# A change to a kernel

A Trainium2 kernel in raw Bass. Each change is traced through the code before it is run; then its result is given, and at the end why.

## The inputs

From the reference program:

~~~python
D_MODEL = 2048
BATCH = 1
SEQ = 256
DEPTH = 1
N_MEM = 256
D_MIX = D_MODEL
D_DELTA = D_MIX // 2
D_CONV = D_MIX - D_DELTA
DN_HEADS = 8
DN_HEAD_DIM = D_DELTA // DN_HEADS
DN_CONV_W = 4
DN_CHUNK = 64
CF_CONV_W = 31
XA_HEADS = 4
XA_HEAD_DIM = D_MODEL // XA_HEADS
D_FF = 4 * D_MODEL
EPS = 1e-6
D_IN = 4 * D_DELTA + 2 * DN_HEADS + 2 * D_CONV
GRID_W = 64
CTX_LEN = 256
MLA_HEADS = 8
MLA_NOPE = 128
MLA_ROPE = 64
MLA_V = 128
MLA_Q_RANK = 512
MLA_KV_RANK = 512
MLA_SCALE = (MLA_NOPE + MLA_ROPE) ** -0.5
ROPE_BASE = 10000.0
NA_HEADS = 4
NA_HEAD_DIM = 128
NA_KH = 8
NA_KW = 16
NA_SCALE = NA_HEAD_DIM ** -0.5
FN_GROUPS = 4
FN_CH = 128
MLA_WIDTH = MLA_HEADS * MLA_V
NA_WIDTH = NA_HEADS * NA_HEAD_DIM
FN_WIDTH = FN_GROUPS * FN_CH
MIX_WIDTH = MLA_WIDTH + NA_WIDTH + FN_WIDTH
IN_SPLITS = (MLA_Q_RANK, MLA_KV_RANK, MLA_ROPE, NA_WIDTH, NA_WIDTH, NA_WIDTH, FN_WIDTH)
IN_COLS = sum(IN_SPLITS)
D_FF_2 = 5632
CONV_W = 3
Q_BLOCK = 128
_drawn_inputs = setup_inputs
def setup_inputs(seed=0):
    out = dict(first_inputs(seed))
    for name, value in second_inputs(seed + 1).items():
        if name != "x":
            out[name + "_2"] = value
    return out
def setup_inputs(seed=0):
    import zlib
    import numpy as np
    out = dict(_drawn_inputs(seed))
    spreads = {}
    factors = {'norm_mix_g': 3.246,
     'dn_norm_g': 6.69,
     'cf_dw_b': 3.19,
     'cf_ln_g': 5.701,
     'cf_ln_b': 6.518,
     'norm_xa_g': 8.0,
     'norm_mem_g': 8.0,
     'norm_mlp_g': 3.243,
     'g_attn_2': 8.0,
     'g_ffn_2': 4.246,
     'g_q_2': 8.0,
     'g_kv_2': 8.0,
     'na_rpb_2': 8.0,
     'conv_b_2': 4.895,
     'g_final_2': 2.783}
    for name, (base, spread) in spreads.items():
        noise = np.random.default_rng([zlib.crc32(name.encode()), seed]).standard_normal(out[name].shape)
        drawn = base * np.exp(spread * noise) if base else spread * noise
        out[name] = __import__('jax').numpy.asarray(drawn.astype(out[name].dtype))
    for name, factor in factors.items():
        out[name] = (out[name] * factor).astype(out[name].dtype)
    return out
~~~

## The kernel

This version passes the check below. Parts that the changes do not touch are left out, as marked.

~~~python
import numpy as np
from contextlib import ExitStack
import concourse.bass as bass
from concourse import mybir
from concourse.alu_op_type import AluOpType as ALU
F32 = mybir.dt.float32
F32R = mybir.dt.float32r
ACT = mybir.ActivationFunctionType
AX = mybir.AxisListType
ds = bass.ds
P = 128
D = 2048
T = 256
DC = D // P
# ... lines 15 to 19 left out
XA_CH = DC // XA_H
# ... lines 21 to 30 left out
SLOT = 1024
RAW_N, SPL_N, MOD_N = 8, 4, 2
NCOL = 256
LAG = 3
class Phase:
    def __init__(self, name, nblocks, chunks, per_body=2, per_slot=4, ncol=NCOL, flip=False, mod=0):
        self.name, self.nblocks, self.chunks, self.flip, self.mod = name, nblocks, chunks, flip, mod
        self.K, self.per_slot, self.ncol = per_body, per_slot, ncol
        self.iters = nblocks // per_body
        self.slots_per_block = -(-chunks // per_slot)
        self.S = self.slots_per_block * per_body
        self.slots = self.slots_per_block * nblocks
FF1_ROUNDS = 4
FF2_ROUNDS = (16, 16, 12)
def phases():
# ... lines 46 to 56 stand in the diff
            out += [Phase("cq", 2, DC), Phase("naq", 2, DC), Phase("fn", 2, DC)]
        out += [Phase("kr_" + who, 1, DC, per_body=1, per_slot=8, ncol=P)]
    for who in ("c", "x"):
        out += [Phase("kn_" + who, 4, LC, per_body=4), Phase("v_" + who, 4, LC, per_body=4, flip=True)]
    out += [Phase("qn", 4, LC, per_body=4), Phase("qr", 2, LC, per_body=2)]
    out += [Phase("wout2", 8, DC)]
    for r, n in enumerate(FF2_ROUNDS):
# ... lines 64 to 91 stand in the diff
        out[name] = (at, at + n)
        at += n
    return out, at
PV, N_PV = columns([
    ("norm_mix", DC), ("norm_mem", DC), ("norm_xa", DC), ("norm_mlp", DC), ("norm_final", DC),
    ("g_attn", DC), ("g_ffn", DC), ("g_final", DC), ("g_q", LC), ("g_kv", LC), ("dn_norm", 1),
    ("cf_b", 8), ("ln_g", 8), ("ln_b", 8), ("dn_conv", 24 * DN_TAPS), ("cf_conv", 8 * CF_TAPS),
    ("ff_conv", 88 * 3), ("ff_b", 88), ("b_mod", 96), ("c", DC), ("c_ctx", DC), ("a_log", 8), ("dt", 8),
])
CM, N_CM = columns([
    ("levels", 7 * P), ("upper", P), ("below", P), ("w_ba", DC * 16)])
# ... lines 103 to 106 left out
def build(nc, x_t, mem_t, ctx_t, stream, mods, pvec, eye, cmix, catt, na_bias, na_mask, out_t):
    es = ExitStack()
    with es:
        def sb(name, shape, dt=F32, stack=None):
            return (stack or es).enter_context(nc.sbuf_tensor(name, shape, dt))
        def sem(name):
            return es.enter_context(nc.semaphore(name))
        raw = sb("raw", [P, RAW_N, SLOT])
        whi = sb("whi", [P, SPL_N, SLOT], F32R)
        wlo = sb("wlo", [P, SPL_N, SLOT], F32R)
        act = sb("act", [P, 2, DC, T], F32R)
        h = sb("h", [P, DC, T])
        tmp = sb("tmp", [P, DC, T])
# ... lines 120 to 124 left out
        modt = sb("modt", [P, P])
        msum = sb("msum", [P, 2, MOD_BODIES * 4])
# ... lines 127 to 129 left out
        with ExitStack() as first:
            modraw = sb("modraw", [P, MOD_N, SLOT], stack=first)
            modacc = sb("modacc", [P, 2, MOD_COL], stack=first)
            with ExitStack() as mixer:
                qkvT = sb("qkvT", [P, 24, T], stack=mixer)
                zT = sb("zT", [P, 8, T], stack=mixer)
                cin = sb("cin", [P, 8, T + CF_TAPS - 1], stack=mixer)
            with ExitStack() as cross:
                memK = sb("memK", [P, DC, T], stack=cross)
                memV = sb("memV", [P, TT, D], stack=cross)
            with ExitStack() as mlp:
                hid = sb("hid", [P, 2, DC, T], F32R, stack=mlp)
        with ExitStack() as second:
            cq = sb("cq", [P, LC, T], stack=second)
            ckv = sb("ckv", [P, 2, LC, T], stack=second)
            kr = sb("kr", [P, 2, T], stack=second)
            with ExitStack() as local:
                naK = sb("naK", [P, NA_H, 2, T], stack=local)
                naV = sb("naV", [P, 2, TT, NA_H * P], stack=local)
                naQ = sb("naQ", [P, NA_H, T], stack=local)
                fT = sb("fT", [P, FN_G, T], stack=local)
                bias = sb("bias", [P, NA_H, TT, T], stack=local)
                mask = sb("mask", [P, TT, T], stack=local)
            with ExitStack() as latent:
                kN = sb("kN", [P, MLA_H, 2, T], stack=latent)
                mlaV = sb("mlaV", [P, 2, TT, MLA_H * P], stack=latent)
                qR = sb("qR", [P, MLA_H // 2, T], stack=latent)
# ... lines 157 to 175 left out
        def par(name, k=0, n=1):
            return pv[:, PV[name][0] + k:PV[name][0] + k + n] if isinstance(k, int) else pv[:, ds(k + PV[name][0], n)]
        def cc(table, name):
            return cz[:, table[name][0]:table[name][1]]
        raw_in = [sem(f"raw_in{k}") for k in range(RAW_N)]
        mod_in = [sem(f"mod_in{k}") for k in range(MOD_N)]
        mod_used = sem("mod_used")
# ... lines 183 to 226 left out
        class Counts:
            def __init__(self, eng):
                self.eng, self.base = eng, {}
            def at(self, s, n):
                v = n + self.base.get(s.name, 0)
                if not isinstance(v, int) or v > 0:
# ... lines 233 to 235 left out
        class Chain:
# ... lines 237 to 249 left out
            def end(self, iters):
                assert self.n == self.mark, (self.n, self.mark)
                self.n, self.i, self.per = self.n + self.per * (iters - 1), 0, 0
        block = es.enter_context(nc.Block())
        def over(eng, ph, slot_of, evac_fn, chain, links, extra=None):
            ends = [(k + 1) * ph.slots_per_block - 1 + LAG for k in range(ph.K)]
            order = list(PH.values())
            n = order.index(ph)
            slot_fn = slot_of(ph)
            def body(i, first, done):
                for j in range(ph.S):
                    if j >= done:
                        slot_fn(i, j)
                    if extra:
                        extra(i, j)
                    for k, t in enumerate(ends):
                        if t == j:
                            evac_fn(i * ph.K + k, (ph.block0 + k) % 2, k)
                        elif t - ph.S == j and not first:
                            evac_fn((i - 1) * ph.K + k, (ph.block0 + k) % 2, k)
            body(0, True, min(PRE, ph.S) if n else 0)
            if ph.iters > 1:
                with eng.Fori(1, ph.iters) as i:
                    chain.loop(i, links)
                    body(i, False, 0)
                chain.end(ph.iters)
            after = order[n + 1] if n + 1 < len(order) else None
            for j in range(LAG):
                if after and j < min(PRE, after.S):
                    slot_of(after)(0, j)
                for k, t in enumerate(ends):
                    if t - ph.S == j:
                        evac_fn((ph.iters - 1) * ph.K + k, (ph.block0 + k) % 2, k)
        @block.sync
        def _(sp):
            def load(body, j):
                sp.wait_ge(split_done, body * RAW_N + (j + 1))
                sp.dma_start(raw[:, j, :], stream[ds(body * RAW_N + j, 1), :, :].rearrange("a p n -> (a p) n")
                             ).then_inc(raw_in[j], 16)
            def load_mod(body, q):
                sp.wait_ge(mod_used, body * 4 + (q + 1))
                sp.dma_start(modraw[:, q % MOD_N, :], mods[ds(body * 4 + q, 1), :, :].rearrange("a p n -> (a p) n")
                             ).then_inc(mod_in[q % MOD_N], 16)
            def bodies(first, last, mod=False):
                with sp.Fori(first, last) as b:
                    for j in range(RAW_N):
                        load(b, j)
                        if mod and j % 2:
                            load_mod(b - first, j // 2)
            for q in range(4):
# ... lines 300 to 307 stand in the diff
            sp.dma_start(out_t, tmp[:, :, :]).then_inc(stored, 16)
            sp.wait_ge(stored, 16)
        @block.gpsimd
        def _(pool):
            pool.dma_start(ones[:, :], eye[:, P:2 * P]).then_inc(ones_in, 16)
# ... lines 313 to 323 left out
        C_SILU, GAIN_X, GAIN_C, GAIN_F, SM, ROOT, H_ROOT, L2, ON = 0, 32, 48, 64, 96, 104, 110, 128, 176
# ... lines 325 to 334 left out
        def step(table, ch, name):
            return sum(len(table[k]) for k in range(ch)) + table[ch].index(name) + 1
# ... lines 337 to 343 left out
        def _(pe):
            c = Counts(pe)
            def phase(ph, src, c0=0, after=None):
                def body(i):
                    for k in range(ph.K):
                        b = bank[(ph.block0 + k) % 2]
                        pe.wait_ge(block_free, i * ph.K + (ph.block0 + k + 1))
                        for sl in range(ph.slots_per_block):
                            j = k * ph.slots_per_block + sl
                            pe.wait_ge(split_done, i * ph.S + (ph.slot0 + j + 1 + RAW_N))
                            if after and k == 0:
                                c.at(after[0], after[1] + (sl + 1) * after[2])
                            buf = (ph.slot0 + j) % SPL_N
                            for ci in range(ph.per_slot):
                                kc = sl * ph.per_slot + ci
                                for hf in range(ph.ncol // P if not ph.flip else TT):
                                    for n, (wx, ax) in enumerate(((whi, 0), (whi, 1), (wlo, 0))):
                                        if ph.flip:
                                            lhs = src[:, ax, c0 + kc, hf * P:(hf + 1) * P]
                                            rhs = wx[:, buf, ci * NCOL:(ci + 1) * NCOL]
                                        else:
                                            lhs = wx[:, buf, ci * ph.ncol + hf * P:ci * ph.ncol + (hf + 1) * P]
                                            rhs = src[:, ax, c0 + kc, :]
                                        mm = pe.matmul(b[:, hf * T:(hf + 1) * T], lhs, rhs,
                                                       start=(kc == 0 and hf == 0 and n == 0),
                                                       stop=(kc == ph.chunks - 1 and n == 2), skip_group_check=True)
                            mm.then_inc(slot_used, 1)
                            if ph.mod and j == MOD_OUT_AT:
                                mod_matmuls(ph, i)
                if ph.iters > 1:
                    with pe.Fori(0, ph.iters) as i:
                        body(i)
                else:
# ... lines 377 to 383 stand in the diff
                                       ones[:, 0:1], start=True, stop=True, skip_group_check=True)
                mm.then_inc(mod_out, 1)
            def row_sums(out, src, tok, start, stop):
                return pe.matmul(out, src[:, tok], ones[:, 0:1], start=start, stop=stop, skip_group_check=True)
            def over_features(out, col, n, start=True):
# ... lines 389 to 396 left out
            def norm(chunks=DC, first=False):
# ... lines 398 to 419 left out
            def phase_in(name):
                phase(PH[name], act, after=(act_ready, 0, 1))
                c.end(act_ready, DC // 4)
# ... lines 423 to 426 left out
            for q in range(DC // 4):
                c.at(normed, q + 1)
                for k in range(4 * q, 4 * q + 4):
                    for mt in range(TT):
                        mm = pe.matmul(bank[4][:, 16 * mt:16 * mt + 16], tmp[:, k, mt * P:(mt + 1) * P],
                                       cc(CM, "w_ba")[:, 16 * k:16 * k + 16], start=(k == 0 and mt == 0), stop=(k == DC - 1),
# ... lines 433 to 707 left out
        def _(sc):
            c = Counts(sc)
            chain = Chain(sc, act_step)
            def slot(ph):
                def f(i, j):
                    at = ph.slot0 + j
                    sc.wait_ge(raw_in[at % RAW_N], i * (16 * (ph.S // RAW_N)) + 16 * (at // RAW_N + 1))
                    sc.wait_ge(slot_used, i * ph.S + (at + 1))
                    sc.activation(whi[:, at % SPL_N, :], raw[:, at % RAW_N, :], ACT.Copy).then_inc(hi_done, 1)
# ... lines 717 to 753 left out
            def relu2(ph):
# ... lines 755 to 782 left out
            def phase(name, evac, links=0, extra=None):
                over(sc, PH[name], slot, evac(PH[name]), chain, links, extra)
# ... lines 785 to 809 left out
            sc.activation(small[:, C_SILU:C_SILU + 2 * DC], pv[:, PV["c"][0]:PV["c_ctx"][1]], ACT.Silu).then_inc(mod_ready, 1)
            phase("glu", glu)
            phase("qkv", conv4, PH["qkv"].K)
# ... lines 813 to 818 left out
            sc.activation(gt[:, EA, 0:8], par("a_log", 0, 8), ACT.Exp)
            chain(sc.activation(row(LN1), row(A1), ACT.Abs))
            chain(sc.activation(row(LN1), row(LN1), ACT.Exp, scale=-1.0))
# ... lines 822 to 824 left out
            sc.wait_ge(act_step, chain.n)
# ... lines 826 to 839 left out
            for q in range(2):
                c.at(cf_dve, 4 + q)
                for k in range(4 * q, 4 * q + 4):
                    ins = sc.activation(tmp[:, 8 + k, :], tmp[:, k, :], ACT.Silu, bias=par("ln_b", k))
                chain(ins)
# ... lines 845 to 890 left out
            for q in range(2):
                sc.activation(tmp[:, 4 * q:4 * q + 4, :], qkvT[:, 16 + 4 * q:20 + 4 * q, :], ACT.Square).then_inc(on_act, 1)
            c.at(on_dve, 1)
            sc.activation(small[:, ON:ON + 16], small[:, ON:ON + 16], ACT.Sqrt).then_inc(on_act, 1)
            for p in range(4):
# ... lines 896 to 908 stand in the diff
                return f
            phase("wout", squared, 0, memory_squares)
            before("memk")
            norm(None)
            phase("memk", to(memK), 0, h_sqrt(6))
            phase("memv", to(memV, flip=True))
            before("wq")
            norm(None, rooted=True)
            phase("wq", to(tmp))
# ... lines 918 to 947 left out
                c.end(probs_t, len(units))
                c.end(heads, len(units) // 2)
            before("wo")
            attention("cross")
            phase("wo", squared)
# ... lines 953 to 959 stand in the diff
            sc.wait_ge(ctx_in, 16)
            norm(context, shift=96, beside=h_sqrt(0))
            def h_squares(i, j):
                if 1 <= j <= 4:
# ... lines 964 to 967 left out
            phase("nav_c", to(naV[:, 1, :, :], flip=True))
# ... lines 969 to 972 left out
            phase("nav_x", to(naV[:, 0, :, :], flip=True))
# ... lines 974 to 999 left out
            phase("v_c", to(mlaV[:, 1, :, :], flip=True))
# ... lines 1001 to 1003 left out
            phase("v_x", to(mlaV[:, 0, :, :], flip=True))
# ... lines 1005 to 1018 left out
        def _(ve):
            c = Counts(ve)
            chain = Chain(ve, dve_step)
            ve.memset(cin[:, :, 0:CF_TAPS - 1], 0.0).then_inc(split_done, RAW_N)
# ... lines 1023 to 1025 left out
            mod_mark = {}
            def mod_store(n, both):
                ve.wait_ge(mod_out, n)
                return ve.tensor_copy(msum[:, 0:both, ds(n * 4 - 4, 4)], bank[2][:, 0:4 * both].rearrange("p (a b) -> p a b", a=both))
            def mod_chunk(ph, i, k):
# ... lines 1031 to 1049 stand in the diff
                        ins = ve.tensor_scalar(acc, wt, col, None, ALU.mult)
                    else:
                        ins = ve.scalar_tensor_tensor(acc, wt, col, acc, ALU.mult, ALU.add)
                if k % 2:
                    ins.then_inc(mod_used, 1)
                else:
                    chain.tick(ins)
                    mod_mark[k] = chain.now()
            def slot(ph):
                def f(i, j):
                    at = ph.slot0 + j
                    ks = MOD_AT[j] if ph.mod and j < len(MOD_AT) else ()
                    for k in ks[:1]:
                        mod_chunk(ph, i, k)
                    ve.wait_ge(hi_done, i * ph.S + (at + 1))
                    ve.tensor_tensor(wlo[:, at % SPL_N, :], raw[:, at % RAW_N, :], whi[:, at % SPL_N, :].bitcast(F32),
# ... lines 1066 to 1073 left out
            def conv4(ph):
                def f(n, b, k):
                    c.at(ev_a, n + 1)
                    for j in range(1, DN_TAPS):
                        for hf in range(2):
                            o = ev[:, 0, hf * T + j:(hf + 1) * T]
                            ins = ve.scalar_tensor_tensor(o, b2(b)[:, hf, 0:T - j], conv4_w[:, 8 * k + 4 * hf + 3 - j:8 * k + 4 * hf + 4 - j], o,
                                                          ALU.mult, ALU.add)
                            if j == DN_TAPS - 1 and hf:
                                ins.then_inc(block_free, 1)
                            else:
                                ins.then_inc(dve_step, 1)
                                chain.n += 1
                        if j < DN_TAPS - 1:
                            ve.wait_ge(dve_step, chain.i * chain.per + chain.n)
# ... lines 1089 to 1095 left out
            def resid(gate=None, squares=False):
                def make(ph):
                    def f(n, b, k):
                        onto(n, b)
                        if squares and not (isinstance(n, int) and n == 0):
                            c.at(res_sq, n)
                            chain(ve.tensor_tensor(stat[:, 1, :], stat[:, 1, :], ev[:, (k - 1) % 2, :], ALU.add))
                    def onto(n, b):
                        done(ph, n)
                        if gate is None:
                            ve.tensor_tensor(h[:, ds(n * 2, 2), :], b2(b), h[:, ds(n * 2, 2), :], ALU.add).then_inc(block_free, 1)
                        else:
                            for hf in range(2):
                                o = h[:, ds(n * 2 + hf, 1), :]
                                ins = ve.scalar_tensor_tensor(o, b2(b)[:, hf:hf + 1, :], modt[:, ds(n * 2 + (gate + hf), 1)], o,
                                                              ALU.mult, ALU.add)
# ... lines 1112 to 1114 left out
            def relu2(ph):
# ... lines 1116 to 1121 left out
            def gated(first):
                def make(ph):
                    def f(n, b, k):
                        c.at(ev_a, n * 2 + 1)
                        for j, so, do in ((0, slice(0, T - 1), slice(1, T)), (2, slice(1, T), slice(0, T - 1))):
                            for hf in range(2):
                                o = ev[:, 0, hf * T + do.start:hf * T + do.stop]
                                ins = ve.scalar_tensor_tensor(o, b2(b)[:, hf, so], par("ff_conv", n * 6 + (6 * first + 3 * hf + j)), o,
                                                              ALU.mult, ALU.add)
                                if j == 2 and hf:
                                    ins.then_inc(block_free, 1)
                                else:
                                    ins.then_inc(dve_step, 1)
                                    chain.n += 1
                            if j == 0:
                                ve.wait_ge(dve_step, chain.i * chain.per + chain.n)
                        c.at(ev_a, n * 2 + 2)
                        chain(ve.tensor_tensor(ev[:, 1, T:2 * T], ev[:, 1, 0:T], ev[:, 0, T:2 * T], ALU.mult))
                        t = ev[:, 1:2, T:2 * T]
                        chain(ve.tensor_copy(hid[:, 0, ds(n, 1), :], t))
                        ve.tensor_tensor(hid[:, 1, ds(n, 1), :], t, hid[:, 0, ds(n, 1), :].bitcast(F32), ALU.subtract).then_inc(ev_v, 1)
                    return f
# ... lines 1144 to 1150 stand in the diff
                phase(name, resid(gate, True), ph.K, extra)
                c.at(res_sq, ph.nblocks)
                ve.tensor_tensor(stat[:, 1, :], stat[:, 1, :], ev[:, 1, :], ALU.add).then_inc(res_sum, 1)
# ... lines 1154 to 1163 stand in the diff
                        c.end(h_std, 1)
                return f
            def norm(src, gain, chunks=DC, c0=0, shift=None, into=None, ahead=False, scaled=False, b=3):
                if not ahead and not scaled:
                    c.at(sums, 1)
                    ve.tensor_scalar(small[:, ROOT:ROOT + TT], bank[b][:, 0:TT], 1.0 / (chunks * P), EPS, ALU.mult, ALU.add).then_inc(var, 1)
# ... lines 1170 to 1179 left out
                def lower(q):
# ... lines 1181 to 1185 left out
                    else:
                        for k in range(4 * q, 4 * q + 4):
                            ins = ve.scalar_tensor_tensor(act[:, 1, k, :], tmp[:, k, :], modt[:, shift + k:shift + k + 1],
                                                          act[:, 0, k, :].bitcast(F32), ALU.add, ALU.subtract)
# ... lines 1190 to 1202 left out
            def g(name):
                return lambda k: par(name, k)
# ... lines 1205 to 1211 left out
            def conv31(ph, i0, stage=False):
                def f(i, j):
                    if stage and j == LAG:
                        chain(ve.tensor_copy(conv4_w, par("dn_conv", i * 8 * ph.K, 8 * ph.K)))
                    chunk = i + i0
                    if isinstance(chunk, int) and chunk < 0:
                        if j == ph.S - 1:
                            c.at(gate_pe, 1)
                        return
                    if j == 0:
                        ve.wait_ge(block_free, chunk + (FREE + 1))
                        ve.tensor_copy(conv_x.rearrange("p (a b) -> p a b", a=1), cin[:, ds(chunk, 1), :])
                        ve.tensor_copy(conv_w[:, 0:CF_TAPS], par("cf_conv", chunk * CF_TAPS, CF_TAPS))
                        chain(ve.tensor_copy(conv_w[:, CF_TAPS:], par("cf_b", chunk)))
                    for t in range(j * CF_TAPS // ph.S, (j + 1) * CF_TAPS // ph.S):
# ... lines 1227 to 1229 left out
                        if t == 0:
                            ins = ve.tensor_scalar(acc, x_, w, conv_w[:, CF_TAPS:], ALU.mult, ALU.add)
                        elif t == 1:
                            ins = ve.tensor_scalar(acc, x_, w, None, ALU.mult)
                        else:
                            ins = ve.scalar_tensor_tensor(acc, x_, w, acc, ALU.mult, ALU.add)
                        chain.tick(ins)
                        conv_mark[t] = chain.now()
                    if j == ph.S - 1:
                        ve.wait_ge(dve_step, conv_mark[CF_TAPS - 1])
                        chain(ve.tensor_tensor(tmp[:, ds(chunk, 1), :], modacc[:, 0:1, 0:T], modacc[:, 1:2, 0:T], ALU.add))
                return f
            CONV_LINKS = 1 + CF_TAPS + 1
            before_qkv = PH["glu"].iters - 1
            phase("glu", glu, CONV_LINKS, conv31(PH["glu"], -1))
            c.end(ev_a, 8)
            phase("qkv", conv4, PH["qkv"].K * 5 + 1 + CONV_LINKS, conv31(PH["qkv"], before_qkv, stage=True))
            c.end(ev_a, 12)
            phase("z", nothing, CONV_LINKS, conv31(PH["z"], before_qkv + PH["qkv"].iters))
# ... lines 1249 to 1267 left out
            ve.tensor_scalar(small[:, L2 + 32:L2 + 34], bank[4][:, 32:34], 1.0 / D_CONV, EPS, ALU.mult, ALU.add).then_inc(l2_dve, 1)
# ... lines 1269 to 1277 left out
            for q in range(2):
                for k in range(4 * q, 4 * q + 4):
                    ins = ve.scalar_tensor_tensor(tmp[:, k, :], tmp[:, k, :], par("ln_g", k), bank[2][:, 0:T], ALU.mult, ALU.mult)
# ... lines 1281 to 1290 left out
            for ch in CHUNKS:
# ... lines 1292 to 1298 left out
                for hg in GROUPS:
# ... lines 1300 to 1303 left out
                    ve.tensor_tensor(DT[hg], bk(hg, 0), every(cc(CM, "below")), ALU.add).then_inc(dl_dve[hg], 1)
# ... lines 1305 to 1343 left out
            ve.tensor_scalar(small[:, ON:ON + 16], bank[4][:, 0:16], 1.0 / P, EPS, ALU.mult, ALU.add).then_inc(on_dve, 1)
            c.at(on_act, 2 + 1)
            ve.reciprocal(small[:, ON:ON + 16], small[:, ON:ON + 16]).then_inc(on_dve, 1)
            for p in range(5):
                if p < 4:
                    c.at(on_pe, p + 2)
                    o = qkvT[:, 16 + 2 * p:18 + 2 * p, :]
                    chain(ve.scalar_tensor_tensor(o, o, par("dn_norm"), b2(4 + p), ALU.mult, ALU.mult))
                    ve.tensor_tensor(o, o, zT[:, 2 * p:2 * p + 2, :], ALU.mult).then_inc(on_dve, 1)
                if p:
                    c.at(on_act, 3 + p)
                    ve.tensor_tensor(act[:, 1, 2 * p - 2:2 * p, :], qkvT[:, 14 + 2 * p:16 + 2 * p, :],
                                     act[:, 0, 2 * p - 2:2 * p, :].bitcast(F32), ALU.subtract).then_inc(act_ready, 1)
# ... lines 1357 to 1363 stand in the diff
                                               tmp[:, 4 * q:4 * q + 4, :].rearrange("p k t -> p t k"), AX.X, ALU.add)
                    ins.then_inc(mem_sum, 1)
            residual("wout", extra=memory_sums)
            norm(memory, g("norm_mem"))
            phase("memk", nothing, 0, h_norm(4))
            phase("memv", nothing)
            norm(h, g("norm_xa"), ahead=True)
            phase("wq", nothing)
            def attention(kind, c0=0):
# ... lines 1373 to 1375 left out
                for u in range(len(units) + 2):
                    if u < len(units):
# ... lines 1378 to 1385 left out
                        if kind == "na":
                            ve.scalar_tensor_tensor(pb[:, 0:T], b[:, 0:T], NA_SCALE, bias[:, hd, mt, :], ALU.mult, ALU.add)
                            chain(ve.tensor_scalar(pb[:, T:2 * T], b[:, T:2 * T], NA_SCALE, None, ALU.mult))
                            src = pb
                        chain(ve.tensor_reduce(small[:, m:m + 1], src, AX.X, ALU.max))
                        ve.tensor_scalar(small[:, m + 1:m + 2], small[:, m:m + 1], -scale, None, ALU.mult).then_inc(maxes, 1)
                        c.at(exps, u + 1)
                        chain(ve.reciprocal(small[:, m + 3:m + 4], small[:, m + 2:m + 3]))
# ... lines 1394 to 1409 left out
            residual("wo")
            norm(h, g("norm_mlp"))
            for r in range(FF1_ROUNDS):
                phase(f"w1_{r}", relu2)
                c.end(ev_a, PH["w1_0"].nblocks)
                if r == FF1_ROUNDS - 1:
                    residual(f"w2_{r}")
                else:
# ... lines 1418 to 1428 stand in the diff
                return lambda k: small[:, at + k:at + k + 1]
            h_norm(0, 5)(0, 0)
            h_norm(-2, 5)(0, 0)
            c.end(spread, 1)
            norm(context, gs(GAIN_C), shift=96)
            def block_norm(i, j):
                if j < 4:
                    for k in range(4 * j, 4 * j + 4):
                        ins = ve.scalar_tensor_tensor(h[:, k, :], h[:, k, :], par("norm_final", k), bank[5][:, T:2 * T], ALU.mult, ALU.mult)
                    ins.then_inc(h_normed, 1)
                else:
                    q = j - 4
                    c.at(h_sq, q + 1)
                    ins = ve.tensor_reduce(ev[:, q // 2, q % 2 * T:(q % 2 + 1) * T],
                                           tmp[:, 4 * q:4 * q + 4, :].rearrange("p k t -> p t k"), AX.X, ALU.add)
# ... lines 1444 to 1460 left out
            for hd in range(NA_H):
                chain(ve.tensor_tensor(bias[:, hd, :, :], bias[:, hd, :, :], mask[:, :, :], ALU.add))
# ... lines 1463 to 1468 left out
            ve.tensor_scalar(small[:, ROOT:ROOT + 6], bank[3][:, 0:6], 1.0 / LAT, EPS, ALU.mult, ALU.add).then_inc(var, 1)
# ... lines 1470 to 1477 left out
            for n, (src, gain) in enumerate(((ckv[:, 1, :, :], "g_kv"), (ckv[:, 0, :, :], "g_kv"), (cq[:, :, :], "g_q"))):
                c.at(spread, n + 1)
                for k in range(LC):
                    ins = ve.scalar_tensor_tensor(tmp[:, LC * n + k, :], src[:, k, :], par(gain, k), bank[5 + n][:, 0:T],
# ... lines 1482 to 1495 left out
            for n in range(1 + MLA_H // 2):
# ... lines 1497 to 1501 left out
                chain(ve.tensor_tensor(stat[:, 1, 0:T], bank[3 + n][:, 0:T], cc(CA, "sin"), ALU.mult))
                ve.tensor_tensor(x_, stat[:, 0, 0:T], stat[:, 1, 0:T], ALU.add).then_inc(rope_dve, 1)
# ... lines 1504 to 1516 left out
def slots_of(w, ph, cols=None):
    if cols is not None:
        w = np.concatenate([w[:, a:b] for a, b in cols], axis=1)
    n = ph.nblocks * ph.ncol
    assert w.shape == (ph.chunks * P, n), (ph.name, w.shape)
    w = w.reshape(ph.slots_per_block, ph.per_slot, P, ph.nblocks, ph.ncol)
    return w.transpose(3, 0, 2, 1, 4).reshape(ph.slots, P, SLOT)
def per_partition(v):
    return np.ascontiguousarray(v).reshape(-1, P).T
def feature_major(x):
    return x.reshape(T, -1, P).transpose(2, 1, 0).reshape(P, -1)
def kernel(**a):
    import concourse.bacc as bacc
    from concourse.bass_utils import run_bass_kernel_spmd
    a = {k: np.asarray(v) for k, v in a.items()}
    w_in, w_in2 = a["w_in"][0], a["w_in_2"][0]
    parts = {}
    parts["qkv"] = slots_of(w_in[:, 0:3072], PH["qkv"])
    parts["z"] = slots_of(w_in[:, 3072:4096], PH["z"])
    w_ba = w_in[:, 4096:4112]
    g0 = 4112
    parts["glu"] = slots_of(w_in, PH["glu"], [c for i in range(8) for c in (
        (g0 + P * i, g0 + P * (i + 1)), (g0 + 1024 + P * i, g0 + 1024 + P * (i + 1)))])
    parts["wout"] = slots_of(a["w_out"][0], PH["wout"])
    parts["memk"] = slots_of(a["xa_wk"][0], PH["memk"])
    parts["memv"] = slots_of(a["xa_wv"][0], PH["memv"])
    parts["wq"] = slots_of(a["xa_wq"][0], PH["wq"])
    parts["wo"] = slots_of(a["xa_wo"][0], PH["wo"])
    for r in range(FF1_ROUNDS):
        parts[f"w1_{r}"] = slots_of(a["mlp_w1"][0][:, D * r:D * (r + 1)], PH[f"w1_{r}"])
        parts[f"w2_{r}"] = slots_of(a["mlp_w2"][0][D * r:D * (r + 1), :], PH[f"w2_{r}"])
    at = {}
    o = 0
    for name, n in (("cq", LAT), ("ckv", LAT), ("kr", ROPE), ("naq", 512), ("nak", 512), ("nav", 512), ("fn", 512)):
        at[name] = (o, o + n)
        o += n
    for name in ("ckv", "nak", "nav"):
        for who in "cx":
            parts[f"{name}_{who}"] = slots_of(w_in2, PH[f"{name}_{who}"], [at[name]])
    for who in "cx":
        parts[f"kr_{who}"] = slots_of(w_in2, PH[f"kr_{who}"], [at["kr"], at["kr"]])
    for name in ("cq", "naq", "fn"):
        parts[name] = slots_of(w_in2, PH[name], [at[name]])
    ukv, uq = a["w_ukv_2"][0], a["w_uq_2"][0]
    for who in "cx":
        parts[f"kn_{who}"] = slots_of(ukv, PH[f"kn_{who}"], [(256 * i, 256 * i + 128) for i in range(MLA_H)])
        parts[f"v_{who}"] = slots_of(ukv, PH[f"v_{who}"], [(256 * i + 128, 256 * i + 256) for i in range(MLA_H)])
    parts["qn"] = slots_of(uq, PH["qn"], [(192 * i, 192 * i + 128) for i in range(MLA_H)])
    parts["qr"] = slots_of(uq, PH["qr"], [(192 * i + 128, 192 * i + 192) for i in range(MLA_H)])
    parts["wout2"] = slots_of(a["w_out_2"][0], PH["wout2"])
    first = 0
    for r, n in enumerate(FF2_ROUNDS):
        parts[f"up_{r}"] = slots_of(a["w_up_2"][0], PH[f"up_{r}"], [c for i in range(first, first + n) for c in (
            (P * i, P * (i + 1)), (D_FF2 + P * i, D_FF2 + P * (i + 1)))])
        parts[f"down_{r}"] = slots_of(a["w_down_2"][0][P * first:P * (first + n)], PH[f"down_{r}"])
        first += n
# ... lines 1573 to 1580 stand in the diff
    vec = {
        "norm_mix": per_partition(a["norm_mix_g"]), "norm_mem": per_partition(a["norm_mem_g"]),
        "norm_xa": per_partition(a["norm_xa_g"]), "norm_mlp": per_partition(a["norm_mlp_g"]),
        "norm_final": per_partition(a["norm_final_g"]), "g_attn": per_partition(a["g_attn_2"]),
# ... lines 1585 to 1587 left out
        "dn_conv": a["dn_conv_w"][0].reshape(DN_TAPS, 24, P).transpose(2, 1, 0).reshape(P, -1),
        "cf_conv": a["cf_dw_w"][0].reshape(CF_TAPS, 8, P).transpose(2, 1, 0).reshape(P, -1),
        "ff_conv": paired(a["conv_w_2"][0]).transpose(2, 1, 0).reshape(P, -1),
        "ff_b": paired(a["conv_b_2"][0]).T, "b_mod": per_partition(a["b_mod_2"]),
        "c": per_partition(a["c_2"]), "c_ctx": per_partition(a["c_ctx_2"]),
        "a_log": np.broadcast_to(a["dn_a_log"][0], (P, 8)), "dt": np.broadcast_to(a["dn_dt_bias"][0], (P, 8)),
    }
    pvec = np.concatenate([vec[name] for name in PV], axis=1)
    eye = np.concatenate([np.eye(P), np.ones((P, P))], axis=1).astype(np.float32)
    i, j = np.arange(P)[:, None], np.arange(P)[None, :]
    levels = [((i // (2 * s) == j // (2 * s)) & (i % (2 * s) < s) & (j % (2 * s) >= s)).astype(np.float32) for s in (1, 2, 4, 8, 16, 32, 64)]
    upper = (i <= j).astype(np.float32)
    below = np.where(i <= j, 0.0, NEG).astype(np.float32)
    cmix = np.concatenate(levels + [upper, below, w_ba.reshape(DC, P, 16).transpose(1, 0, 2).reshape(P, -1)], axis=1)
    ang = 2 * np.pi * ((i * j) % P) / P
    dft_ch = np.concatenate([np.cos(ang), np.sin(ang)], axis=1)
    tt = np.arange(T)
    ang = 2 * np.pi * ((tt[:, None] * tt[None, :]) % T) / T
    def rows(m):
        return m.reshape(TT, P, T).transpose(1, 0, 2).reshape(P, -1)
    freqs = np.float32(10000.0) ** (-np.arange(16, dtype=np.float32) / 16)
    f = np.arange(P) % ROPE
    pos = np.where(f[:, None] < 32, tt[None, :] // GRID_W, tt[None, :] % GRID_W).astype(np.float32)
    angle = pos * freqs[f % 16][:, None]
    sign = np.where(f % 32 < 16, -1.0, 1.0)[:, None]
    swap = (i == (j ^ 16)).astype(np.float32)
    catt = np.concatenate([dft_ch, rows(np.cos(ang)), rows(-np.sin(ang)), np.cos(angle), sign * np.sin(angle), swap,
                           ], axis=1).astype(np.float32)
    catt = np.concatenate([catt, a["w_fnet_2"][0].transpose(1, 0, 2).reshape(P, -1)], axis=1)
    qr_, qw, kr_, kw = tt[:, None] // GRID_W, tt[:, None] % GRID_W, tt[None, :] // GRID_W, tt[None, :] % GRID_W
    start = np.clip(qw - NA_KW // 2, 0, GRID_W - NA_KW)
    inside = (kw >= start) & (kw < start + NA_KW)
    rel_col = np.clip(kw - qw + NA_KW - 1, 0, 2 * NA_KW - 2)
    table = a["na_rpb_2"][0][:, kr_ - qr_ + NA_KH - 1, rel_col]
    na_bias = table.reshape(NA_H, TT, P, T).transpose(2, 0, 1, 3).reshape(P, -1)
    na_mask = np.where(inside, 0.0, NEG).astype(np.float32).reshape(TT, P, T).transpose(1, 0, 2).reshape(P, -1)
    arrays = {
        "x_t": feature_major(a["x"][0]).reshape(P, DC, T), "mem_t": feature_major(a["mem"][0]), "ctx_t": feature_major(a["ctx_2"][0]),
        "stream": stream, "mods": mods, "pvec": pvec, "eye": eye, "cmix": cmix, "catt": catt, "na_bias": na_bias, "na_mask": na_mask,
# ... lines 1627 to 1629 left out
    for name, v in arrays.items():
        arrays[name] = np.ascontiguousarray(v)
        args.append(nc.dram_tensor(name, v.shape, mybir.dt.from_np(v.dtype), kind="ExternalInput").ap())
    args.append(nc.dram_tensor("out_t", (P, DC, T), F32, kind="ExternalOutput").ap())
    build(nc, *args)
    got = run_bass_kernel_spmd(nc, [arrays], core_ids=[0]).results[0]["out_t"]
    return got.transpose(2, 1, 0).reshape(1, T, D)
~~~

## The check

Each version is built for the chip and then run in the instruction-level simulator with its race detector on. The run must end, and the outputs must be finite and agree with the reference within bounds. A version can fail by a data race, a semaphore race, a deadlock, NaN or inf, wrong values, a read of memory that it has not written, or a refusal by the build. The simulator fills memory that was never written with NaN and refuses most reads of bytes that still belong to an earlier tile. The race detector takes semaphore waits and drains, with what follows from them, as order. Queue order serves between TensorE's matmuls and transposes, except in the row-tile case below; on another engine it does not order a compute instruction's write after an earlier compute instruction's read, whatever the distance. It also counts as data races, when nothing orders them, two engines on one PSUM bank and 32-partition quadrant, reads included; two matmuls from different row tiles of one tiling mode into one bank and quadrant; and two Pool instructions in which different Q7 cores both read or both write the same 16 partitions, the cores being counted from each operand's start partition. A wait on an engine's compute instruction covers its earlier compute instructions. Most reads of SBUF or PSUM bytes last written under another tensor's name are refused, padding included.

## Change 1, to the kernel above

~~~diff
--- before.py
+++ after.py
@@ -46,11 +46,11 @@
     out = [
         Phase("glu", 8, DC), Phase("qkv", 12, DC, per_body=4), Phase("z", 4, DC),
         Phase("wout", 8, DC),
-        Phase("memk", 8, DC, mod=2), Phase("memv", 8, DC, flip=True, mod=2),
-        Phase("wq", 8, DC, mod=2), Phase("wo", 8, DC, mod=2),
+        Phase("memk", 8, DC, per_body=4, mod=2), Phase("memv", 8, DC, per_body=4, flip=True, mod=2),
+        Phase("wq", 8, DC, per_body=4, mod=2), Phase("wo", 8, DC, per_body=4, mod=2),
     ]
     for r in range(FF1_ROUNDS):
-        out += [Phase(f"w1_{r}", 8, DC, mod=1), Phase(f"w2_{r}", 8, DC, mod=1)]
+        out += [Phase(f"w1_{r}", 8, DC, per_body=4, mod=1), Phase(f"w2_{r}", 8, DC, per_body=4, mod=1)]
     for who in ("c", "x"):
         out += [Phase("ckv_" + who, 2, DC), Phase("nak_" + who, 2, DC), Phase("nav_" + who, 2, DC, flip=True)]
         if who == "x":
@@ -64,28 +64,23 @@
         out += [Phase(f"up_{r}", n, DC, per_body=2 if n % 2 == 0 else 1)]
         out += [Phase(f"down_{r}", 8, n, per_body=2 if n == 16 else 8)]
     slot = block = mod = 0
-    with_mod = [ph for ph in out if ph.mod]
     for ph in out:
         ph.slot0, ph.block0 = slot, block
         ph.mod0 = mod
         if ph.mod:
-            n = with_mod.index(ph)
-            ph.mod_half, ph.mod_block0 = n % 2, n // 2 * ph.iters
-            assert (ph.mod == 2) == (ph.mod_block0 < MOD_CTX // 2)
+            assert (ph.mod == 2) == (mod < MOD_CTX) and ph.S == 2 * RAW_N
         slot += ph.slots
         block += ph.nblocks
         mod += ph.iters if ph.mod else 0
         assert ph.iters == 1 or (ph.S % RAW_N == 0 and ph.K % 2 == 0), ph.name
     return {ph.name: ph for ph in out}, slot
 MOD_COL = 512
-MOD_BODIES = 48
-MOD_CTX = 16
-MOD_K = DC // 2
-MOD_AT = ((0, 1), (2, 3), (4,), (5,), (6,), (7,))
-MOD_OUT_AT = 4
+MOD_BODIES = 24
+MOD_CTX = 8
+MOD_AT = ((0, 1), (2,), (3,), (4,), (5,), (6,), (7,), (8, 9), (10,), (11,), (12,), (13,), (14,), (15,))
+MOD_OUT_AT = 12
 PRE = 3
 PH, N_SLOTS = phases()
-MOD_ORDER = [(ph.mod_half, ph.mod_block0 + i) for ph in PH.values() if ph.mod for i in range(ph.iters)]
 def columns(parts):
     at, out = 0, {}
     for name, n in parts:
@@ -300,8 +295,8 @@
                 sp.dma_start(h[:, 4 * q:4 * q + 4, :], x_t[:, 4 * q:4 * q + 4, :]).then_inc(src_in[q], 16)
             with_mod = PH["memk"].slot0 // RAW_N
             bodies(0, with_mod)
-            bodies(with_mod, with_mod + MOD_BODIES, True)
-            bodies(with_mod + MOD_BODIES, N_SLOTS // RAW_N)
+            bodies(with_mod, with_mod + 2 * MOD_BODIES, True)
+            bodies(with_mod + 2 * MOD_BODIES, N_SLOTS // RAW_N)
             for j in range(N_SLOTS % RAW_N):
                 load(N_SLOTS // RAW_N, j)
             sp.wait_ge(out_ready, 1)
@@ -377,7 +372,7 @@
                     body(0)
             def mod_matmuls(ph, i):
                 mb = i + ph.mod0
-                pe.wait_ge(mod_used, mb * 4 + (4 + MOD_N))
+                pe.wait_ge(mod_used, mb * 8 + (8 + MOD_N))
                 for w in range(ph.mod):
                     for n in range(MOD_COL // P):
                         mm = pe.matmul(bank[2][:, 4 * w + n:4 * w + n + 1], modacc[:, w, n * P:(n + 1) * P],
@@ -896,13 +891,13 @@
                 c.at(on_dve, p + 3)
                 sc.activation(act[:, 0, 2 * p:2 * p + 2, :], qkvT[:, 16 + 2 * p:18 + 2 * p, :], ACT.Copy).then_inc(on_act, 1)
             def memory_squares(i, j):
-                if isinstance(i, int) and j == LAG + 1:
+                if isinstance(i, int) and i == 0 and j == LAG + 1:
                     sc.wait_ge(mem_in, 16)
                     for q in range(4):
                         sc.activation(tmp[:, 4 * q:4 * q + 4, :], memory[:, 4 * q:4 * q + 4, :], ACT.Square).then_inc(mem_sq, 1)
             def h_sqrt(at):
                 def f(i, j):
-                    if isinstance(i, int) and j == at:
+                    if isinstance(i, int) and i == 0 and j == at:
                         c.at(h_var, 1)
                         sc.activation(small[:, H_ROOT:H_ROOT + TT], small[:, H_ROOT:H_ROOT + TT], ACT.Sqrt).then_inc(h_std, 1)
                         c.end(h_var, 1)
@@ -953,7 +948,7 @@
             before("w1_0")
             norm(None)
             for r in range(FF1_ROUNDS):
-                phase(f"w1_{r}", relu2, 2)
+                phase(f"w1_{r}", relu2, PH["w1_0"].K)
                 c.end(ev_v, PH["w1_0"].nblocks)
                 phase(f"w2_{r}", squared if r == FF1_ROUNDS - 1 else nothing)
             before("ckv_c")
@@ -1031,19 +1026,19 @@
                 mb = i + ph.mod0
                 q = k // 2
                 if k % 2 == 0:
-                    ve.wait_ge(mod_in[q % MOD_N], mb * 32 + 16 * (q // MOD_N + 1))
+                    ve.wait_ge(mod_in[q % MOD_N], mb * 64 + 16 * (q // MOD_N + 1))
                 if k == 0:
                     if not isinstance(mb, int):
                         mod_store(mb, ph.mod)
                     elif mb:
                         mod_store(mb, 2 if mb <= MOD_CTX else 1)
                 elif k % 2 == 0:
-                    ve.wait_ge(mod_used, mb * 4 + (k // 2 + MOD_N))
+                    ve.wait_ge(mod_used, mb * 8 + (k // 2 + MOD_N))
                 else:
                     ve.wait_ge(dve_step, mod_mark[k - 1])
                 for w in range(ph.mod):
                     wt = modraw[:, q % MOD_N, (k % 2) * MOD_COL:(k % 2 + 1) * MOD_COL]
-                    at = C_SILU + DC * w + MOD_K * ph.mod_half + k
+                    at = C_SILU + DC * w + k
                     col = small[:, at:at + 1]
                     acc = modacc[:, w, :]
                     if k == 0:
@@ -1144,7 +1139,7 @@
                 return make
             def phase(name, evac, links=0, extra=None):
                 ph = PH[name]
-                over(ve, ph, slot, evac(ph), chain, links + (MOD_K // 2 if ph.mod else 0), extra)
+                over(ve, ph, slot, evac(ph), chain, links + (DC // 2 if ph.mod else 0), extra)
             def residual(name, gate=None, extra=None):
                 ph = PH[name]
                 chain(ve.memset(stat[:, 1, :], 0.0))
@@ -1154,10 +1149,10 @@
                 c.end(res_sq, ph.nblocks)
             def h_norm(at, b=4):
                 def f(i, j):
-                    if isinstance(i, int) and j == at:
+                    if isinstance(i, int) and i == 0 and j == at:
                         c.at(h_sums, 1)
                         ve.tensor_scalar(small[:, H_ROOT:H_ROOT + TT], bank[b][:, 0:TT], 1.0 / D, EPS, ALU.mult, ALU.add).then_inc(h_var, 1)
-                    if isinstance(i, int) and j == at + 2:
+                    if isinstance(i, int) and i == 0 and j == at + 2:
                         c.at(h_std, 1)
                         ve.reciprocal(small[:, H_ROOT:H_ROOT + TT], small[:, H_ROOT:H_ROOT + TT]).then_inc(h_root, 1)
                         c.end(h_sums, 1)
@@ -1357,7 +1352,7 @@
             ve.memset(small[:, 121:122], 0.0).then_inc(mod_used, MOD_N)
             ve.memset(small[:, 126:127], 0.0).then_inc(mixed, 1)
             def memory_sums(i, j):
-                if isinstance(i, int) and j == PH["wout"].S - 1:
+                if isinstance(i, int) and i == 0 and j == PH["wout"].S - 1:
                     for q in range(4):
                         c.at(mem_sq, q + 1)
                         ins = ve.tensor_reduce(memK[:, q, :],
@@ -1418,11 +1413,8 @@
                     phase(f"w2_{r}", resid())
             chain(mod_store(MOD_BODIES, 1))
             for w, to_, n in ((0, 0, 96), (1, 96, 32)):
-                parts = msum[:, w, 0:2 * n].rearrange("p (a b c) -> p a b c", b=2, c=16)
-                modt_ = modt[:, to_:to_ + n].rearrange("p (a c) -> p a c", c=16)
-                b_ = par("b_mod", 0, n).rearrange("p (a c) -> p a c", c=16)
-                chain(ve.tensor_tensor(modt_, parts[:, :, 0, :], b_, ALU.add))
-                chain(ve.tensor_tensor(modt_, modt_, parts[:, :, 1, :], ALU.add))
+                ins = ve.tensor_tensor(modt[:, to_:to_ + n], msum[:, w, 0:n], par("b_mod", 0, n), ALU.add)
+            chain(ins)
             for to_, sc_at, name in ((GAIN_X, 16, "g_attn"), (GAIN_C, 112, "g_attn"), (GAIN_F, 64, "g_ffn")):
                 chain(ve.scalar_tensor_tensor(small[:, to_:to_ + DC], modt[:, sc_at:sc_at + DC], 1.0, par(name, 0, DC), ALU.add, ALU.mult))
             def gs(at):
@@ -1573,8 +1565,7 @@
     stream = np.empty((N_SLOTS, P, SLOT), np.float32)
     for name, ph in PH.items():
         stream[ph.slot0:ph.slot0 + ph.slots] = parts.pop(name)
-    mods = a["w_mod_2"][0].reshape(2, MOD_K // 2, 2, P, -1, MOD_COL).transpose(0, 4, 1, 3, 2, 5)
-    mods = np.stack([mods[half, blk] for half, blk in MOD_ORDER]).reshape(-1, P, SLOT)
+    mods = a["w_mod_2"][0].reshape(DC // 2, 2, P, MOD_BODIES, MOD_COL).transpose(3, 0, 2, 1, 4).reshape(-1, P, SLOT)
     def paired(v):
         v = v.reshape(v.shape[:-1] + (2, D_FF2 // P, P))
         return v.swapaxes(-3, -2).reshape(v.shape[:-3] + (88, P))
~~~

### Trace

1. The hunks in order.
   - phases(): memk, memv, wq, wo, w1_r and w2_r go to four blocks a body; mod_half and mod_block0 go.
   - Constants: MOD_BODIES 24, MOD_CTX 8, a 14-entry MOD_AT, MOD_OUT_AT 12; MOD_K and MOD_ORDER go.
   - SP: bounds of the three `bodies` loops (raw_in, mod_in).
   - PE: the mod_used target before bank 2 is written.
   - ScalarE: `i == 0` in memory_squares and h_sqrt; links of w1.
   - DVE mod_chunk: targets on mod_in and mod_used; the column of `small`.
   - DVE: link count, h_norm, memory_sums, the final modt sum.
   - Host: layout of `mods`.

2. Shapes. Eight blocks by four gives iters 2, slots_per_block 4, S 16. Twelve mod phases (4 + 8) with two bodies each are 24. mod0 runs 0, 2, 4, 6 for memk, memv, wq, wo, then 8 for w1_0, so `(ph.mod == 2) == (mod < MOD_CTX)` holds in all twelve, and `ph.S == 2 * RAW_N` is 16. `ph.S % RAW_N == 0 and ph.K % 2 == 0` holds too. MOD_CTX is set before `PH, N_SLOTS = phases()` runs.

3. Does SP issue the right number of loads? memk.slot0 is 32 + 48 + 16 + 32 = 128, so with_mod is 16. The mod phases hold 12 * 32 = 384 slots, 48 SP bodies, which is `2 * MOD_BODIES`. Each issues four mod loads: 192, and DVE takes 24 * 8 = 192. SP numbers loads `body * 4 + q`, so body mb takes 8mb to 8mb+7, and the buffer parity agrees with q % 2 on both sides.

4. Mod semaphores. Each DVE body uses four loads per buffer, 64 increments. At mb = 0, q = 0 the wait is 16; q = 7 waits 64; at mb = 1, q = 0 it is 80, the fifth load into buffer 0. At mb = 23, q = 7 it is 1472 + 64 = 1536 = 96 * 16. All match full completions, as the Trainium skill's DMA page requires; can two loads in flight share one of these semaphores? Load m+2 waits mod_used for m+3, which with the initial MOD_N = 2 means load m has been consumed, so no.

5. mod_used. Odd k increments, eight a body. At mb = 0, k = 2 the wait is 1 + 2 = 3: the initial 2 plus k = 1. At k = 14 it is 9, after k = 13's seventh. At mb = 1, k = 2 it is 11 = 2 + 8 + 1. PE waits mb * 8 + 10, the whole body. Odd k waits the mark of k - 1. Each accumulation is therefore ordered after its predecessor, which matters because the Trainium skill's VectorE page says the DRAIN does not make a same-engine read-after-write safe.

6. MOD_AT covers 0 to 15 once each: j = 0 has 0, 1; j = 7 has 8, 9; the other twelve have one. A slot with two entries existed before at j = 0 and 1; the line that runs `ks[1:]` is left out.

7. Can PE at slot 12 and DVE deadlock? PE finishes slot 12, then waits for k = 15, which DVE issues at the start of j = 13, ahead of `ve.wait_ge(hi_done, ...)` for slot 13. Before that DVE has evacuations at j = 6 and 10 (ends 6, 10, 14, 18), for blocks 0 and 1, finished by PE slot 7. The split of slot 12 needs slot 12's hi_done, which looks back SPL_N slots in slot_used. None needs anything after PE slot 12. The ScalarE evacuation at j = 14 needs block 2, slots 8 to 11. No cycle.

8. Can SP block it? Mod load m follows raw load 2m+1 and waits for chunk 2m-3. Raw 14 follows mod 6, which waits for k = 9 at j = 7. Mod 7 follows raw 15, which needs the split of slot 7, and waits for k = 11 at j = 9; DVE needs mod 7 at j = 12. At a phase tail DVE runs j = 0 to 2, chunks 0 to 3, needing mods 0 and 1 behind raws 1 and 3; those need only splits of the finished body. Closed.

9. modacc and bank 2. Chunk 0 overwrites modacc after `ve.wait_ge(mod_out, n)` with n = mb, so PE's reads of the previous body are done. The store reads bank 2; PE's next write there waits for mod_used increments that follow the store on DVE. Widths: at mb = 8, w1_0's first, `2 if mb <= MOD_CTX` stores two columns sets; inside a loop the previous body is in the same phase, so ph.mod fits. The last phase's tail does not start a body, and `mod_store(MOD_BODIES, 1)` writes columns 92 to 95 of 96.

10. Chain counts. Even k ticks eight times a body, and `DC // 2` is 8. residual passes ph.K = 4, one chain for each evacuation in the loop: previous k = 3 and current 0, 1, 2. ScalarE's w1 links of 2 for two blocks become 4. `(k - 1) % 2` alternates, and block 7 has k = 3, so the trailing add of `ev[:, 1, :]` is the right half provided ScalarE alternates. The squared body is left out, and so are both relu2 bodies; no evacuation printed for the changed phases indexes by a raw k.

11. Raw pipeline. ScalarE waits i * 32 + 16 * (at // 8 + 1), two rounds of eight a body. PE's block_free uses i * 4 + block0 + k + 1. The banks alternate with k, and block0 stays even. Fori(1, 2) is already taken by z, whose iters is 2.

12. The `i == 0` tests: body(0) passes the integer 0 and the direct calls `h_norm(0, 5)(0, 0)` do too. If a one-trip loop gave an integer 1, the test prevents a second run, and mod_chunk's integer branch still picks the right width. memk's j = 4 and 6 keep their place against the first end, 6.

13. Values. `mods` reshapes rows as q, half, partition and columns as body, 512; the transpose gives slot mb * 8 + q with half-major columns, which `(k % 2) * MOD_COL` reads. Row chunk k pairs with `C_SILU + DC * w + k`, within 0 to 31. PE puts column block n in bank 2 and DVE's `mod_store` copies it to msum[4mb + n], so modt's 96 columns and b_mod's 96 line up; context has 8 * 4 = 32. The two adds write disjoint columns, and the chain on the second covers the first. msum 32 to 95 of w = 1 is never read.

14. Weighing. No fault follows from the printed lines. The riskiest new access is PE's read of modacc at slot 12, closed by `pe.wait_ge(mod_used, mb * 8 + (8 + MOD_N))`, with k = 15 issued ahead of slot 13's wait. Some risk stays with the unprinted relu2 bodies under four blocks. The forecast is that the version passes.

Verdict before the run: it passes the check (chance of passing: 86 in 100).

### Result

The version passed the check.

## Why change 1 passed

A near version deadlocked:

~~~text
DeadlockException: Deadlock detected!
simulate(): machine quiescent with 43 timeline(s) still parked — deadlock:
  core 0 I-13920: parked on SemWait { wait: SyncWait { sync_type: semaphore, id: 132, ant_name: Some("h_var"), wait_mode: sem_ge_imm, wait_value: Some(2), wait_reg: None }, receive_overhead_ns: 8 }
  core 0 I-18504: parked on SemWait { wait: SyncWait { sync_type: semaphore, id: 131, ant_name: Some("h_sums"), wait_mode: sem_ge_imm, wait_value: Some(2), wait_reg: None }, receive_overhead_ns: 7 }
[cut]
~~~

From that version to this one:

~~~diff
--- before.py
+++ after.py
@@ -892,5 +892,5 @@
                 sc.activation(act[:, 0, 2 * p:2 * p + 2, :], qkvT[:, 16 + 2 * p:18 + 2 * p, :], ACT.Copy).then_inc(on_act, 1)
             def memory_squares(i, j):
-                if isinstance(i, int) and j == LAG + 1:
+                if isinstance(i, int) and i == 0 and j == LAG + 1:
                     sc.wait_ge(mem_in, 16)
                     for q in range(4):
@@ -898,5 +898,5 @@
             def h_sqrt(at):
                 def f(i, j):
-                    if isinstance(i, int) and j == at:
+                    if isinstance(i, int) and i == 0 and j == at:
                         c.at(h_var, 1)
                         sc.activation(small[:, H_ROOT:H_ROOT + TT], small[:, H_ROOT:H_ROOT + TT], ACT.Sqrt).then_inc(h_std, 1)
@@ -1150,8 +1150,8 @@
             def h_norm(at, b=4):
                 def f(i, j):
-                    if isinstance(i, int) and j == at:
+                    if isinstance(i, int) and i == 0 and j == at:
                         c.at(h_sums, 1)
                         ve.tensor_scalar(small[:, H_ROOT:H_ROOT + TT], bank[b][:, 0:TT], 1.0 / D, EPS, ALU.mult, ALU.add).then_inc(h_var, 1)
-                    if isinstance(i, int) and j == at + 2:
+                    if isinstance(i, int) and i == 0 and j == at + 2:
                         c.at(h_std, 1)
                         ve.reciprocal(small[:, H_ROOT:H_ROOT + TT], small[:, H_ROOT:H_ROOT + TT]).then_inc(h_root, 1)
@@ -1353,5 +1353,5 @@
             ve.memset(small[:, 126:127], 0.0).then_inc(mixed, 1)
             def memory_sums(i, j):
-                if isinstance(i, int) and j == PH["wout"].S - 1:
+                if isinstance(i, int) and i == 0 and j == PH["wout"].S - 1:
                     for q in range(4):
                         c.at(mem_sq, q + 1)
~~~

The rule comes from the code: a block that waits for a signal raised once and moves that wait's base with `c.end` must be emitted once. In `h_norm` and `h_sqrt`, `isinstance(i, int)` stood for "first body". With two blocks a body `memk` had four iterations, so `Fori(1, 4)` covered several trips and only `body(0, ...)` met the test. With four blocks it has two, and the loop is `Fori(1, 2)`. The near version's run indicates that such a one-trip loop hands the body the integer 1; how `Fori` does so is not printed.

On that second pass `c.end(h_sums, 1)` and `c.end(h_var, 1)` have already moved the base to 1, so `c.at(..., 1)` waits for 2. The message shows those two waits: `h_sums` at 2 (I-18504, likely DVE in `h_norm`) and `h_var` at 2 (I-13920, likely ScalarE in `h_sqrt`). DVE gets no second `h_sums`, so it never raises `h_var` again. The line raising `h_sums` is left out.

`i == 0` removes the second emission whether the loop gives 1 or a loop value. The same test in `memory_squares` and `memory_sums` changes nothing here: `wout` keeps two blocks a body and four iterations. The mod pipeline's recounted targets agree: eight `mod_used` increments and 64 per `mod_in` semaphore a body.

On a chip. No chip run of this version is shown, and a pass in the simulator leaves that open.

The trace in hindsight. The forecast was right. Step 12 decided it: "If a one-trip loop gave an integer 1, the test prevents a second run", the very case the near version failed on. It was left conditional, since the printed code does not show what `Fori` yields, and step 14 named the `modacc` read as riskiest instead. One detail of step 1 is false: the diff rewrites two of the three `bodies` calls, not three, and their bounds keep their values, since the old MOD_BODIES of 48 equals `2 * MOD_BODIES` now. Steps 6 and 10 rested in part on left-out lines (`ks[1:]`, `squared`, both `relu2` bodies). The pass settles for the simulator step 10's doubt about `relu2` under four blocks, and step 7's question of a deadlock.

To carry over. When a change cuts a phase's loop to one remaining trip, check every `isinstance(i, int)` guard that means "first body": if the builder passes an integer for that trip, a one-time wait is emitted again, with a raised target where `c.end` has moved its base.
